# A change to a kernel

A Trainium2 kernel in raw Bass. Each change is traced through the code before it is run; then its result is given, and at the end why.

## The inputs

From the reference program:

~~~python
D_MODEL = 1024
BATCH = 1
SEQ = 1024
DEPTH = 2
DEC_BATCH = 8
DEC_SEQ = 16
PAST_LEN = 1024
CHUNK = 64
Q_BLOCK = 128
N_EVEN = (DEPTH + 1) // 2
N_ODD = DEPTH // 2
DN_ALPHA = (2.0 * DEPTH) ** 0.25
DN_BETA = (8.0 * DEPTH) ** -0.25
LN_EPS = 1e-5
NORM_EPS = 1e-6
ROPE_THETA = 500000.0
MLA_HEADS = 8
MLA_Q_LORA = 256
MLA_KV_LORA = 256
MLA_NOPE = 64
MLA_ROPE = 32
MLA_V = 64
MLA_SCALE = (MLA_NOPE + MLA_ROPE) ** -0.5
RET_HEADS = 8
RET_DK = 64
RET_DV = 64
RET_THETA = 10000.0
GLA_HEADS = 4
GLA_DK = 64
GLA_DV = 128
GLA_LOW_RANK = 16
GLA_GATE_NORM = 16.0
SWA_HEADS = 8
SWA_KV_HEADS = 2
SWA_GROUP = SWA_HEADS // SWA_KV_HEADS
SWA_HD = 64
WINDOW = 128
WINDOW_CHUNKS = WINDOW // CHUNK
SWA_ROT = SWA_HD // 4
SWA_SCALE = SWA_HD ** -0.5
D_FF = 2816
CONV_W = 3
EVEN_SIZES = (MLA_Q_LORA, MLA_KV_LORA, MLA_ROPE, RET_HEADS * RET_DK, RET_HEADS * RET_DK, RET_HEADS * RET_DV, RET_HEADS * RET_DV)
IN_EVEN = sum(EVEN_SIZES)
IN_ODD = sum(ODD_SIZES)
~~~

The reference program's inputs, by name, type and shape:

~~~text
x_prompt: float32 [1, 1024, 1024]
x_sample: float32 [8, 16, 1024]
cache_mla_ckv: float32 [1, 8, 1024, 256]
cache_mla_kpe: float32 [1, 8, 1024, 32]
state_ret: float32 [1, 8, 8, 64, 64]
state_gla: float32 [1, 8, 4, 64, 128]
cache_swa_k: float32 [1, 8, 128, 2, 64]
cache_swa_v: float32 [1, 8, 128, 2, 64]
state_ffn_conv: float32 [2, 8, 2, 5632]
w_in_even: float32 [1, 1024, 2592]
mla_q_norm: float32 [1, 256]
mla_w_uq: float32 [1, 256, 768]
mla_kv_norm: float32 [1, 256]
mla_w_ukv: float32 [1, 256, 1024]
ret_norm: float32 [1, 512]
w_out_even: float32 [1, 1024, 1024]
w_in_odd: float32 [1, 1024, 2320]
gla_w_a2: float32 [1, 16, 256]
gla_b_a: float32 [1, 256]
gla_norm: float32 [1, 512]
swa_sinks: float32 [1, 8]
w_out_odd: float32 [1, 1024, 1024]
ffn_w_up: float32 [2, 1024, 5632]
ffn_conv_w: float32 [2, 3, 5632]
ffn_conv_b: float32 [2, 5632]
ffn_w_down: float32 [2, 2816, 1024]
ln_mix_g: float32 [2, 1024]
ln_mix_b: float32 [2, 1024]
ln_ffn_g: float32 [2, 1024]
ln_ffn_b: float32 [2, 1024]
~~~

## The kernel

This version passes the check below. Parts that the changes do not touch are left out, as marked.

~~~python
from contextlib import contextmanager
import numpy as np
import concourse.bass as bass
from concourse import mybir
F = mybir.dt.float32
R = mybir.dt.float32r
ACT = mybir.ActivationFunctionType
ALU = mybir.AluOpType
AX = mybir.AxisListType
P = 128
D = 1024
KD = D // P
SEQ = 1024
TP = SEQ // P
NT = TP + 1
TOK = NT * P
NB = 8
ST = 16
# ... lines 19 to 21 left out
NORM_EPS = 1e-6
# ... lines 23 to 25 left out
HD = 64
FF = 2816
NJ = FF // P
GRP = 384
# ... lines 30 to 33 left out
        self.eng, self.sem, self.done, self.n, self.i, self.per = eng, sem, 0, 0, None, 0
# ... lines 35 to 39 left out
    def loop(self, count, per):
        self.done, self.n, self.per = self.done + self.n, 0, per
        with self.eng.Fori(0, count) as i:
            self.i = i
            yield i
        assert self.n == per, (str(self.sem), "links in a turn:", self.n)
        self.done, self.n, self.i = self.done + count * per, 0, None
class Ctx:
    def __init__(self, nc, A):
        self.nc, self.A = nc, A
    def sb(self, name, shape, dt=F):
        return self.nc.alloc_sbuf_tensor(name, shape, dt)
    def sem(self, name):
        return self.nc.alloc_semaphore(name=name)
def one(ap, i):
    return ap[bass.ds(i, 1)].squeeze(0)
class Split:
    def __init__(self, c, name, n, width, src, ring=4):
        self.c, self.n, self.width, self.src, self.ring = c, n, width, src, ring
        self.raw = c.sb(name + "_raw", [P, ring, width])
        self.hi = c.sb(name + "_hi", [P, n, width], R)
        self.lo = c.sb(name + "_lo", [P, n, width], R)
        self.ld = [c.sem(f"{name}_loaded{s}") for s in range(ring)]
        self.w_hi = c.sem(name + "_hi_done")
        self.w_split = [c.sem(f"{name}_split_{e}") for e in ("pool", "dve")]
    def load(self, sp, i=0):
        for k in range(self.n):
            sp.wait_ge(self.w_split[k % 2], i * (self.n // 2) + k // 2 + 1)
            sp.dma_start(self.raw[:, k % self.ring, :], self.src(i, k)).then_inc(self.ld[k % self.ring], 16)
    def make_hi(self, act, i=0, ks=None):
        for k in ks or range(self.n):
            act.wait_ge(self.ld[k % self.ring], i * (self.n // self.ring) * 16 + (k // self.ring + 1) * 16)
            self.c.nc.scalar.activation(self.hi[:, k, :], self.raw[:, k % self.ring, :], ACT.Copy).then_inc(self.w_hi, 1)
    def free_slots(self, pool):
        for split in self.w_split:
            pool.sem_inc(split, self.ring // 2)
    def make_lo(self, eng, ops, half, i=0):
        for k in range(half, self.n, 2):
            eng.wait_ge(self.w_hi, i * self.n + k + 1)
            ops.tensor_tensor(self.lo[:, k, :], self.raw[:, k % self.ring, :],
                              self.hi[:, k, :].bitcast(F), ALU.subtract).then_inc(self.w_split[half], 1)
    def wait(self, pe, k, i=0):
        pe.wait_ge(self.w_split[k % 2], i * (self.n // 2) + k // 2 + 1 + self.ring // 2)
def mm3(nc, out, a, b, first, last):
    nc.tensor.matmul(out, a[0], b[0], start=first, stop=False)
    nc.tensor.matmul(out, a[0], b[1], start=False, stop=False)
    return nc.tensor.matmul(out, a[1], b[0], start=False, stop=last)
def project_tile(c, pe, w, t, out, cols, i=0):
    for k in range(KD):
        if t == 0:
            w.wait(pe, k, i)
        xs = slice(t * P, (t + 1) * P)
        last = mm3(c.nc, out, (c.xTh[:, k, xs], c.xTl[:, k, xs]), (w.hi[:, k, cols], w.lo[:, k, cols]),
                   k == 0, k == KD - 1)
    return last
def phase_start(c):
    nc, A = c.nc, c.A
    ld, hi, ms = c.sem("start_loaded"), c.sem("start_hi"), c.sem("start_done")
    raw = c.XM
# ... lines 99 to 121 left out
    nc, A, PS = c.nc, c.A, c.PS
# ... lines 123 to 126 left out
    nrm = c.sb("lat_norm", [P, 512])
    tmp = c.sb("kpe_tmp", [P, GRP])
    prj, ev, tr, tev, kp = (c.sem("lat_" + s) for s in ("projected", "evacuated", "transposed", "latT_ready", "kpe_projected"))
    rs_in, rs_out, nd, ld, outs, dch, ach = (c.sem("lat_" + s) for s in
                                       ("squares", "rstd", "normed", "consts", "stored", "dve", "act"))
# ... lines 132 to 207 left out
    link(nc.vector.tensor_reduce(out=mx, in_=scores, axis=AX.X, op=ALU.max))
    return nc.vector.tensor_scalar(nm, mx, -scale, None, ALU.mult)
def phase_mla_prompt(c, M):
    nc, A, PS = c.nc, c.A, c.PS
# ... lines 212 to 224 left out
    (wvl, wla, wlb, vp, vr, prj, ca, cd, kcp, ap_, ar, sc, nms, ex, tr, ptd, pta, pv, ow, dch) = (c.sem("mla_" + s) for s in names)
# ... lines 226 to 235 left out
    with nc.Block() as block:
# ... lines 237 to 252 left out
        def _(pe):
# ... lines 254 to 261 left out
            with pe.Fori(0, MLA_H // 2) as r:
# ... lines 263 to 298 left out
                def transposes(u):
                    pe.wait_ge(ex, U * r + u + 1)
                    if u:
                        evacuated(u - 1)
                    for b in range(u % TP + 1):
                        last = nc.tensor.transpose(PS[:, 4 + b // 4, tok(b % 4)], Pb[:, u % 2, tok(b)], c.ident[:])
                    last.then_inc(tr, 1)
                def values(u):
                    x, i = u // TP, u % TP
                    pe.wait_ge(ow, U * r + u + 1)
                    for b in range(i + 1):
                        last = nc.tensor.matmul(PS[:, 6, 0:64], PTs[:, u % 2, b, :], V[:, b, bass.ds((2 * r + x) * 64, 64)],
                                                start=b == 0, stop=b == i)
                    last.then_inc(pv, 1)
# ... lines 313 to 375 left out
        def _(dve):
            link = Chain(dve, dch)
            nc.vector.tensor_copy(KTb[64:96, :], M.KT[64:96, 0:SEQ]).then_inc(kcp, 1)
            with link.loop(MLA_H // 2, 78) as r:
                def chunk(x, n):
                    g = CHUNKS[n]
                    dve.wait_ge(prj, 10 * r + 5 * x + n + 1)
                    xs = slice(g * GRP, (g + 1) * GRP)
# ... lines 384 to 415 left out
def phase_mla_sample(c, M):
    nc, A, PS = c.nc, c.A, c.PS
    NK = PAST // P + 1
# ... lines 419 to 430 left out
    (kl0, kl1, ol_, vl, qd, sc, nms, ex, tr, pt, pv, orr, otr, otd, uv, dch) = (c.sem("ms_" + s) for s in names)
    rcd = c.sem("ms_reciprocal")
    kl = (kl0, kl1)
    scored = PS[:, 0:3, :].rearrange("p b n -> p (b n)")[:, 0:NK * P]
# ... lines 435 to 447 left out
    with nc.Block() as block:
# ... lines 449 to 457 left out
        def _(sp):
            sp.dma_start(M.KT[96:97, 0:NB * P], A["mla_own"]).then_inc(ol_, 16)
            def load(b, s):
                sp.dma_start(ckvT[:, s], one(A["c_ckvT"], b)).then_inc(kl[s], 16)
                sp.dma_start(kpeT[s][64:96, 0:PAST], one(A["c_kpeT"], b)).then_inc(kl[s], 16)
# ... lines 463 to 509 left out
        def _(act):
            def step(b, s, now, last1, last2):
                if now:
                    act.wait_ge(nms, b + 1)
                    nc.scalar.activation(Pb[:, s, :], scored, ACT.Exp, bias=nm[:, s:s + 1], scale=MLA_SCALE, accum_out=rs[:, s:s + 1]).then_inc(ex, 1)
                if last1:
                    act.wait_ge(tr, b)
                    nc.scalar.activation(PTs[:, 1 - s, 4:NK, :], PS[:, 4:6, :].rearrange("p b n -> p (b n)")[:, 0:(NK - 4) * P]
                                         .rearrange("p (b n) -> p b n", n=P), ACT.Copy).then_inc(pt, 1)
# ... lines 519 to 526 left out
        def _(dve):
            def prepare(b, s):
# ... lines 529 to 531 left out
                nc.vector.tensor_copy(qpb[64:96, s, :].rearrange("p (h t) -> p h t", h=MLA_H),
                                      M.qpe[64:96, :, bass.ds(b * ST, ST)]).then_inc(qd, 1)
            def step(b, s, now, last1, last2):
                if now:
                    dve.wait_ge(sc, b + 1)
                    nc.vector.tensor_reduce(out=mx[:, s:s + 1], in_=scored, axis=AX.X, op=ALU.max).then_inc(dch, 1)
                    dve.wait_ge(dch, b + 1)
                    nc.vector.tensor_scalar(nm[:, s:s + 1], mx[:, s:s + 1], -MLA_SCALE, None, ALU.mult).then_inc(nms, 1)
                    if not isinstance(b, int) or b + 1 < NB:
                        prepare(b + 1, 1 - s)
                if last2:
                    dve.wait_ge(pv, b - 1)
                    dve.wait_ge(rcd, b - 1)
                    dve.wait_ge(otr, b - 1)
                    nc.vector.tensor_scalar(ol[:], PS[:, 6, 0:256], ri[:, s:s + 1], None, ALU.mult).then_inc(orr, 1)
                if last1:
                    dve.wait_ge(tr, b)
# ... lines 549 to 552 left out
            prepare(0, 0)
            slots(dve, step)
            dve.wait_ge(uv, 1)
            nc.vector.tensor_copy(c.XM[:, TP, 0:512], PS[:, 0, :])
def phase_linear(c, ret, G=None):
    nc, A, PS = c.nc, c.A, c.PS
    tag = "ret" if ret else "gla"
# ... lines 560 to 576 stand in the diff
    vm = c.sb(tag + "_vm", [P, NB, P])
    squares = c.sb(tag + "_squares", [P, NT * P])
    st = c.sb(tag + "_stat", [P, NT * HH])
    nrm = c.sb(tag + "_normw", [P, 512])
    if ret:
# ... lines 582 to 822 stand in the diff
    gaT = c.sb("gaT", [32, TOK])
    wa = c.sb("w_a2", [17, 256])
    g = c.sb("g_log", [P, NT, 256])
    a = c.sb("g_abs", [P, NT, 256])
    names = ("consts", "projected", "gaT_ready", "ones", "logits", "gates", "sums", "sum_read", "steps", "dve", "act", "x")
    (cl, prj, gr, on, lg, gt, su, srd, dn, dch, ach, _) = (c.sem("gate_" + s) for s in names)
    with nc.Block() as block:
        @block.sync
        def _(sp):
            sp.dma_start(wa[:], A["w_a2b"]).then_inc(cl, 16)
            w.load(sp)
            sp.wait_ge(cl, 16)
        @block.gpsimd
        def _(pool):
            w.free_slots(pool)
            w.make_lo(pool, nc.gpsimd, 0)
            nc.gpsimd.memset(gaT[:], 1.0).then_inc(on, 1)
        @block.tensor
        def _(pe):
            for q in range(3):
                xs = slice(q * GRP, (q + 1) * GRP)
                for k in range(KD):
                    w.wait(pe, k)
                    last = mm3(nc, PS[:, q, 0:GRP], (w.hi[:, k, :], w.lo[:, k, :]), (c.xTh[:, k, xs], c.xTl[:, k, xs]), k == 0, k == KD - 1)
                last.then_inc(prj, 1)
            pe.wait_ge(cl, 16)
# ... lines 849 to 867 left out
        def _(act):
            w.make_hi(act)
            act.wait_ge(on, 1)
            for q in range(3):
                act.wait_ge(prj, q + 1)
                nc.scalar.activation(gaT[0:16, q * GRP:(q + 1) * GRP], PS[0:16, q, 0:GRP], ACT.Copy).then_inc(gr, 1)
            act.wait_ge(lg, 1)
            af = a[:].rearrange("p t n -> p (t n)")
            nc.scalar.activation(af, lgp, ACT.Abs).then_inc(ach, 1)
            act.wait_ge(ach, 1)
            nc.scalar.activation(af, af, ACT.Exp, scale=-1.0).then_inc(ach, 1)
# ... lines 879 to 881 left out
            eB = G.eB[:].rearrange("p t n -> p (t n)")
            eN = G.eN[:].rearrange("p t n -> p (t n)")
# ... lines 884 to 902 left out
def phase_swa(c):
    nc, A, PS = c.nc, c.A, c.PS
    W = 384
    NK = NB + 1
    w = Split(c, "swaw", KD, 2 * W, lambda i, k: A["w_swa"][k])
    qk = c.sb("swa_qk", [P, 3, 320])
# ... lines 909 to 917 left out
    ta = c.sb("swa_ta", [P, 5, 16])
    tb = c.sb("swa_tb", [P, 5, 16])
# ... lines 920 to 923 left out
    (cl, chl, prj, qkr, vr, tr, qkT, sc, nms, ex, ptt, ptr, pta, pv, ow, outs, dch, cpy, ko) = (c.sem("swa_" + s) for s in names)
# ... lines 925 to 930 left out
    with nc.Block() as block:
# ... lines 932 to 954 left out
        def _(pe):
            with pe.Fori(0, 2) as i:
                def project(t):
                    xs = slice(t * P, (t + 1) * P)
                    for k in range(KD):
                        if t == 0:
                            w.wait(pe, k)
                        rhs = tuple(part[:, k, bass.ds(i * W, W)] for part in (w.hi, w.lo))
                        last = mm3(nc, PS[:, t % 2, 0:W], (c.xTh[:, k, xs], c.xTl[:, k, xs]), rhs, k == 0, k == KD - 1)
                    last.then_inc(prj, 1)
                def transposes(t):
                    pe.wait_ge(qkr, 9 * i + t + 1)
                    pe.wait_ge(qkT, 9 * i + t + 1)
                    for q in range(2):
                        nc.tensor.transpose(PS[:, 2, q * P:(q + 1) * P], qk[:, t % 3, q * P:(q + 1) * P], c.ident[:])
                    last = nc.tensor.transpose(PS[0:64, 3, 0:P], qk[:, t % 3, 256:320], c.ident[:])
                    last.then_inc(tr, 1)
                def scores(t):
                    pe.wait_ge(qkT, 9 * i + t + 2)
                    for h in range(4):
                        o = PS[:, 4 + h // 2, (h % 2) * 256:(h % 2) * 256 + 256]
                        keys = KT[0:HD + 4, max(t - 1, 0) * P:(t + 1) * P]
                        last = nc.tensor.matmul(o[:, 0:P] if t == 0 else o, QT[0:HD + 4, slot(t), h, :], keys, start=True, stop=True,
                                                skip_group_check=True)
                    last.then_inc(sc, 1)
# ... lines 980 to 989 left out
                def values(t):
                    nb = 1 if t == 0 else 2
                    pe.wait_ge(ptr, UN * i + t + 1)
                    pe.wait_ge(vr, 9 * i + t + 1)
                    for h in range(4):
                        for b in range(nb):
                            last = nc.tensor.matmul(PS[:, 6, h * 64:(h + 1) * 64], PTs[:, t % 2, h * nb + b, :], v[:, t - nb + 1 + b, :],
                                                    start=b == 0, stop=b == nb - 1, skip_group_check=True)
                    last.then_inc(pv, 1)
# ... lines 999 to 1171 left out
        self.ep, self.var, self.std, self.rs, self.nd, self.gd, self.xr = (c.sem(tag + s) for s in names)
# ... lines 1173 to 1206 left out
    nc, A, PS = c.nc, c.A, c.PS
# ... lines 1208 to 1215 left out
    (gl, xl, xu, mt, mh, ml, om, xt, xh, xlo, dch) = (c.sem(tag + s) for s in names)
# ... lines 1217 to 1328 left out
def phase_ffn(c, layer):
    nc, A, PS = c.nc, c.A, c.PS
# ... lines 1331 to 1347 left out
    (cl, la, lb, ld, uh, us, dh, dsp, um, ur, c0, cvd, hl, sk, si, gr, ghd, gs, dm, ad, outs, dch) = (c.sem(tag + s) for s in names)
# ... lines 1349 to 1362 left out
    with nc.Block() as block:
# ... lines 1364 to 1409 left out
        def _(pe):
            def up(j):
                for ab in range(2):
                    pe.wait_ge(us, 2 * j + ab + 1)
                    for q in range(3):
                        ge(pe, ur, 6 * j + 3 * ab + q - 2)
                        xs = slice(q * GRP, (q + 1) * GRP)
# ... lines 1417 to 1478 left out
        def _(dve):
# ... lines 1480 to 1486 left out
            def gate(j):
                dve.wait_ge(si, j + 1)
                dve.wait_ge(cvd, 2 * j + 2)
                ge(dve, gs, j)
                nc.vector.tensor_tensor(gf[:, 0:SEQ], cv[:, 0, 2:US], cv[:, 1, 2:US], ALU.mult)
                new_a, new_b = (cv[:, ab, US:].rearrange("p (b t) -> p b t", b=NB)[:, :, 2:] for ab in range(2))
                nc.vector.tensor_tensor(gf[:, SEQ:].rearrange("p (b t) -> p b t", b=NB), new_a, new_b, ALU.mult).then_inc(gr, 1)
            def add(j, t, par):
# ... lines 1495 to 1518 left out
def phase_ffn_norm(c, layer):
    nc, A, PS = c.nc, c.A, c.PS
# ... lines 1521 to 1524 left out
    (cl, xt, xh, xlo, dch, outs) = (c.sem(tag + s) for s in names)
    dst = A["x1"] if layer == 0 else A["o_y"]
# ... lines 1527 to 1582 left out
def build(nc, A, mask_columns, stages=99):
    c = Ctx(nc, A)
    c.at = mask_columns
    c.xTh = c.sb("xT_hi", [P, KD, TOK], R)
    c.xTl = c.sb("xT_lo", [P, KD, TOK], R)
    c.XM = c.sb("x_or_mix", [P, NT, D])
    c.ident = c.sb("ident", [P, P])
    c.PS = nc.alloc_psum_tensor("psum", [P, 8, 512], F)
# ... lines 1591 to 1618 left out
    if stages > 7:
        with nc.cleanup_on_exit():
            G = Bag()
# ... lines 1622 to 1637 left out
def constants():
    tok = np.arange(P)
# ... lines 1640 to 1643 left out
    tri = (tok[:, None] <= tok[None, :]).astype(np.float32)
# ... lines 1645 to 1654 left out
    for group, members in groups.items():
        rows = max(m[n].shape[0] for n in members)
        parts, at = [], 0
        for n in members:
            full = np.zeros((rows, m[n].shape[1]), np.float32)
            full[:m[n].shape[0]] = m[n]
            cols[n] = at
            at += full.shape[1]
            parts.append(full)
        out[group] = np.concatenate(parts, 1)
    qr = np.zeros((8, 3, 4, P))
    kr = np.zeros((8, NT, P))
    for e in range(2):
        for half in range(2):
            qr[2 * e + half, e] = tok // 64 == half
# ... lines 1670 to 1674 left out
    out["swa_c_rows"] = NEG * (np.arange(NB)[:, None] != np.repeat(np.arange(NB), P)[None, :])
    cos, sin = rope_angles(pos, ROPE, 500000.0)
    out["kpe_tab"] = np.concatenate([cos.T, cos.T, -sin.T, sin.T], 0)
    tiles = lambda a: np.ascontiguousarray(a.reshape(NT, P, -1).transpose(1, 0, 2))
    cos, sin = rope_angles(pos, HD, 10000.0)
    out["ret_cos"] = tiles(np.concatenate([cos, cos], 1))
    out["ret_sin"] = tiles(np.concatenate([-sin, sin], 1))
    cos, sin = rope_angles(pos, HD // 4, 500000.0)
# ... lines 1683 to 1698 stand in the diff
    out = {}
    xs = np.concatenate([f["x_prompt"].reshape(SEQ, D), f["x_sample"].reshape(P, D)])
    out["x_in"] = xs.reshape(NT, P, D)
    out["xT"] = xs.T.reshape(KD, P, TOK).transpose(1, 0, 2).reshape(P, KD * TOK)
    we = f["w_in_even"][0]
    kpe = we[:, 512:544]
    sw = np.concatenate([kpe[:, 16:], kpe[:, :16]], 1)
    out["w_lat"] = np.concatenate([we[:, :512], kpe, sw, kpe, sw], 1).reshape(KD, P, 640)
    parts = [we[:, 544 + 512 * n:544 + 512 * (n + 1)].reshape(D, 4, P) for n in range(4)]
    out["w_ret"] = np.stack(parts, 2).transpose(1, 0, 2, 3).reshape(4, KD, P, 512)
# ... lines 1709 to 1720 left out
    out["state_ret"] = f["state_ret"][0]
# ... lines 1722 to 1758 left out
def returned(o):
# ... lines 1760 to 1763 left out
    kv = []
# ... lines 1765 to 1769 left out
    kp, ks, vp, vs = kv
# ... lines 1771 to 1775 left out
def kernel(**inputs):
# ... lines 1777 to 1781 left out
    A = {n[3:]: nc.dram_tensor(n, a.shape, mybir.dt.from_np(a.dtype), kind="ExternalInput").ap() for n, a in arrays.items()}
    for n, shape in OUTPUTS.items():
        A[n] = nc.dram_tensor(n, shape, F, kind="ExternalOutput").ap()
    A["x1"] = nc.dram_tensor("x_between_layers", (NT, P, D), F, kind="Internal").ap()
# ... lines 1786 to 1788 left out
~~~

## The check

Each version is built for the chip and then run in the instruction-level simulator with its race detector on. The run must end, and the outputs must be finite and agree with the reference within bounds. A version can fail by a data race, a semaphore race, a deadlock, NaN or inf, wrong values, a read of memory that it has not written, or a refusal by the build. The simulator fills memory that was never written with NaN and refuses most reads of bytes that still belong to an earlier tile. The race detector takes semaphore waits and drains, with what follows from them, as order. Queue order serves between TensorE's matmuls and transposes, except in the row-tile case below; on another engine it does not order a compute instruction's write after an earlier compute instruction's read, whatever the distance. It also counts as data races, when nothing orders them, two engines on one PSUM bank and 32-partition quadrant, reads included; two matmuls from different row tiles of one tiling mode into one bank and quadrant; and two Pool instructions in which different Q7 cores both read or both write the same 16 partitions, the cores being counted from each operand's start partition. A wait on an engine's compute instruction covers its earlier compute instructions. Most reads of SBUF or PSUM bytes last written under another tensor's name are refused, padding included.

## Change 1, to the kernel above

~~~diff
--- before.py
+++ after.py
@@ -560,17 +560,17 @@
     DK = P if ret else 64
     HH = 2 if ret else 1
     W = 2 * DK + 2 * P
-    w = Split(c, tag + "w", KD, W, lambda i, k: one(A["w_" + tag], i)[k] if not isinstance(i, int) else A["w_" + tag][i, k])
+    w = Split(c, tag + "w", KD, W, lambda i, k: A["w_" + tag][i, k])
     qk = c.sb(tag + "_qk", [P, 3, 2 * DK])
     vz = c.sb(tag + "_v", [P, 4, HH * P])
-    def values(t):
-        return vz[:, t % 4, :].rearrange("p (b d) -> p b d", d=64)[:, 0::3, :] if ret else vz[:, t % 4, :]
-    sg = c.sb(tag + "_gate", [P, NT, P])
+    base = 512 if ret else 0
+    def values(n):
+        return vz[:, n % 4, :].rearrange("p (b d) -> p b d", d=64)[:, 0::3, :] if ret else vz[:, n % 4, :]
+    sg = c.sb(tag + "_gate", [P, 2, NT, P])
     QK = c.sb(tag + "_qkT", [DK, 3, 2, P])
     PT = c.sb(tag + "_pT", [P, 2, HH, P])
     S = c.sb(tag + "_state", [DK, 3, P])
     tS = c.sb(tag + "_kv", [DK, P])
-    os_ = c.sb(tag + "_o", [P, NT, P])
     S0 = c.sb(tag + "_s0", [DK, NB, P])
     SN = c.sb(tag + "_s1", [DK, NB, P])
     Qm = c.sb(tag + "_qTm", [DK, NB, P])
@@ -582,241 +582,306 @@
         rC = c.sb("ret_cos", [P, NT, HD])
         rS = c.sb("ret_sin", [P, NT, HD])
         rp = c.sb("ret_pow", [P, 2, 4 * 4])
-        rG = c.sb("ret_decay", [P, 4, 2, P])
+        rG = c.sb("ret_decay", [P, 4, 2])
+        blk = c.sb("ret_blocks", [P, P])
         ta = c.sb("ret_ta", [P, 4, HD])
         tb = c.sb("ret_tb", [P, 4, HD])
     else:
         Sc = c.sb("gla_sc", [DK, 2, P])
-    names = ("consts", "projected", "qk_ready", "vg_ready", "transposed", "qkT_ready", "scored", "pT_ready", "kv_done", "state_ready",
-             "pv_done", "o_ready", "stats", "rstd", "turn_done", "vm_ready", "s0_loaded", "stored", "s1_ready", "dve", "act", "qm_zero", "s0_free", "sc_ready")
-    (cl, prj, qkr, vgr, tr, qkT, sc, ptr, kv, sr, pv, orr, sti, sto, td, vmr, s0l, outs, s1r, dch, ach, qz, s0f, scr) = (c.sem(f"{tag}_{s}") for s in names)
+    names = ("consts", "projected", "chunk_used", "qk_ready", "vg_ready", "transposed", "qkT_ready", "scored", "pT_ready", "kv_done", "state_ready",
+             "pv_done", "o_ready", "stats", "rstd", "turn_done", "vm_ready", "s0_loaded", "stored", "s1_ready", "dve", "act", "zeroed", "s0_used", "sc_ready")
+    (cl, prj, cu, qkr, vgr, tr, qkT, sc, ptr, kv, sr, pv, orr, sti, sto, td, vmr, s0l, outs, s1r, dch, ach, qz, s0u, scr) = (c.sem(f"{tag}_{s}") for s in names)
     TURNS = 4
+    TILES = TURNS * NT
     N_OUT = 4 if ret else 2
     tri = c.masks[:, c.at["TRI"]:c.at["TRI"] + P]
     tris = c.masks[:, c.at["TRIS"]:c.at["TRIS"] + P]
     with nc.Block() as block:
         @block.sync
         def _(sp):
+            w.load(sp, 0)
             sp.dma_start(nrm[:], A[tag + "_norm"].partition_broadcast(P)).then_inc(cl, 16)
             if ret:
                 sp.dma_start(rC[:], A["ret_cos"]).then_inc(cl, 16)
                 sp.dma_start(rS[:], A["ret_sin"]).then_inc(cl, 16)
                 sp.dma_start(rp[:], A["ret_pow"]).then_inc(cl, 16)
                 sp.dma_start(rG[:], A["ret_decay"]).then_inc(cl, 16)
-            with sp.Fori(0, TURNS) as i:
-                w.load(sp, i)
-            sp.wait_ge(outs, 16 * N_OUT * TURNS + 1)
+                sp.dma_start(blk[:], A["ret_blocks"]).then_inc(cl, 16)
+            sp.wait_ge(qz, 1)
+            for i in range(TURNS):
+                if i:
+                    sp.wait_ge(s0u, i)
+                if ret:
+                    for h in range(2):
+                        sp.dma_start(S0[64 * h:64 * h + 64, :, 64 * h:64 * h + 64],
+                                     A["state_ret"][:, 2 * i + h].rearrange("b k v -> k b v")).then_inc(s0l, 16)
+                else:
+                    sp.dma_start(S0[:], A["state_gla"][:, i].rearrange("b k v -> k b v")).then_inc(s0l, 16)
+                if i + 1 < TURNS:
+                    w.load(sp, i + 1)
+                sp.wait_ge(sr, 9 * i + 9)
+                if ret:
+                    for h in range(2):
+                        sp.dma_start(A["o_ret_p"][2 * i + h], S[64 * h:64 * h + 64, TP % 3, 64 * h:64 * h + 64]).then_inc(outs, 16)
+                else:
+                    sp.dma_start(A["o_gla_p"][i], S[:, TP % 3, :]).then_inc(outs, 16)
+                sp.wait_ge(s1r, i + 1)
+                if ret:
+                    for h in range(2):
+                        sp.dma_start(A["o_ret_s"][:, 2 * i + h].rearrange("b k v -> k b v"),
+                                     SN[64 * h:64 * h + 64, :, 64 * h:64 * h + 64]).then_inc(outs, 16)
+                else:
+                    sp.dma_start(A["o_gla_s"][:, i].rearrange("b k v -> k b v"), SN[:]).then_inc(outs, 16)
+            sp.wait_ge(outs, 16 * N_OUT * TURNS)
         @block.gpsimd
         def _(pool):
-            for started in (prj, td, s0f, qkT, ptr, orr, outs):
-                pool.sem_inc(started, 1)
+            w.free_slots(pool)
             nc.gpsimd.memset(S0[:], 0.0)
             nc.gpsimd.memset(vz[:], 0.0)
             nc.gpsimd.memset(Qm[:], 0.0).then_inc(qz, 1)
-            w.free_slots(pool)
-            with pool.Fori(0, TURNS) as i:
-                w.make_lo(pool, nc.gpsimd, 0, i)
+            w.make_lo(pool, nc.gpsimd, 0, 0)
+            for i in range(TURNS):
+                if i + 1 < TURNS:
+                    w.make_lo(pool, nc.gpsimd, 0, i + 1)
                 pool.wait_ge(vgr, 9 * i + 9)
                 for b in range(NB):
                     dst = vm[:, b, :].rearrange("p (h d) -> p h d", h=2) if ret else vm[:, b, :]
                     own = c.masks[:, c.at["OWN8"] + b:c.at["OWN8"] + b + 1]
                     own = own.unsqueeze(2).broadcast_to([P, 2, 64]) if ret else own.broadcast_to([P, P])
-                    last = nc.gpsimd.tensor_tensor(dst, values(TP), own, ALU.mult)
+                    last = nc.gpsimd.tensor_tensor(dst, values(9 * i + TP), own, ALU.mult)
                 last.then_inc(vmr, 1)
         @block.tensor
         def _(pe):
-            with pe.Fori(0, TURNS) as i:
-                def transposes(t):
-                    pe.wait_ge(qkr, 9 * i + t + 1)
-                    pe.wait_ge(qkT, 9 * i + t + 1)
-                    for q in range(HH):
-                        last = nc.tensor.transpose(PS[:, 2, q * P:(q + 1) * P], qk[:, t % 3, q * P:(q + 1) * P], c.ident[:])
-                    last.then_inc(tr, 1)
-                def scores(t):
-                    pe.wait_ge(qkT, 9 * i + t + 2)
-                    pe.wait_ge(ptr, 9 * i + t + 1)
-                    for h in range(HH):
-                        r = slice(64 * h, 64 * h + 64)
-                        last = nc.tensor.matmul(PS[:, 3 + h, 0:P], QK[r, t % 3, 1, :], QK[r, t % 3, 0, :], start=True, stop=True)
-                    last.then_inc(sc, 1)
-                    pe.wait_ge(vgr, 9 * i + t + 1)
-                    kt = qk[:, t % 3, DK:2 * DK]
-                    if t < TP:
-                        pe.wait_ge(sr, 9 * i + t + 1 if t else 9 * i + 1)
-                        nc.tensor.matmul(PS[0:DK, 6, 0:P], kt, values(t), start=True, stop=True).then_inc(kv, 1)
+            def project(n):
+                i, t = n // NT, n % NT
+                xs = slice(t * P, (t + 1) * P)
+                if n >= 2:
+                    pe.wait_ge(qkr, n - 1)
+                    pe.wait_ge(vgr, n - 1)
+                for k in range(KD):
+                    if t == 0:
+                        w.wait(pe, k, i)
+                    last = mm3(nc, PS[:, n % 2, 0:W], (c.xTh[:, k, xs], c.xTl[:, k, xs]), (w.hi[:, k, :], w.lo[:, k, :]),
+                               k == 0, k == KD - 1)
+                    if t == TP and k < KD - 1:
+                        last.then_inc(cu, 1)
+                last.then_inc(prj, 1)
+            def transposes(n):
+                pe.wait_ge(qkr, n + 1)
+                if n:
+                    pe.wait_ge(qkT, n)
+                for q in range(HH):
+                    last = nc.tensor.transpose(PS[:, 2, q * P:(q + 1) * P], qk[:, n % 3, q * P:(q + 1) * P], c.ident[:])
+                last.then_inc(tr, 1)
+            def scores(n):
+                i, t = n // NT, n % NT
+                pe.wait_ge(qkT, n + 1)
+                if n:
+                    pe.wait_ge(ptr, n)
+                for h in range(HH):
+                    r = slice(64 * h, 64 * h + 64)
+                    last = nc.tensor.matmul(PS[:, 3 + h, 0:P], QK[r, n % 3, 1, :], QK[r, n % 3, 0, :], start=True, stop=True)
+                last.then_inc(sc, 1)
+                pe.wait_ge(vgr, n + 1)
+                kt = qk[:, n % 3, DK:2 * DK]
+                if t < TP:
+                    pe.wait_ge(sr, n + 1)
+                    nc.tensor.matmul(PS[0:DK, 6, 0:P], kt, values(n), start=True, stop=True).then_inc(kv, 1)
+                else:
+                    pe.wait_ge(vmr, i + 1)
+                    pe.wait_ge(sr, n + 1)
+                    for g in range(2):
+                        last = nc.tensor.matmul(PS[0:DK, 6 + g, :], kt, vm[:, 4 * g:4 * g + 4, :].rearrange("p b v -> p (b v)"),
+                                                start=True, stop=True)
+                    last.then_inc(kv, 1)
+            def outputs(n):
+                i, t = n // NT, n % NT
+                pe.wait_ge(ptr, n + 1)
+                if n:
+                    pe.wait_ge(orr, n)
+                if t < TP:
+                    if ret:
+                        nc.tensor.matmul(PS[:, 5, 0:P], QK[:, n % 3, 0, :], S[:, n % 3, :], start=True, stop=False)
                     else:
-                        pe.wait_ge(vmr, i + 1)
-                        pe.wait_ge(sr, 9 * i + 9)
-                        for g in range(2):
-                            last = nc.tensor.matmul(PS[0:DK, 6 + g, :], kt, vm[:, 4 * g:4 * g + 4, :].rearrange("p b v -> p (b v)"),
-                                                    start=True, stop=True)
-                        last.then_inc(kv, 1)
-                def outputs(t):
-                    pe.wait_ge(ptr, 9 * i + t + 2)
-                    pe.wait_ge(orr, 9 * i + t + 1)
-                    if t < TP:
-                        if ret:
-                            nc.tensor.matmul(PS[:, 5, 0:P], QK[:, t % 3, 0, :], S[:, t % 3, :], start=True, stop=False)
-                        else:
-                            pe.wait_ge(scr, 8 * i + t + 1)
-                            nc.tensor.matmul(PS[:, 5, 0:P], QK[:, t % 3, 0, :], Sc[:, t % 2, :], start=True, stop=False)
-                    else:
-                        pe.wait_ge(s0l, 16 * HH * (i + 1))
-                        for b in range(NB):
-                            nc.tensor.matmul(PS[:, 5, 0:P], Qm[:, b, :], S0[:, b, :], start=b == 0, stop=False)
-                    for h in range(HH):
-                        last = nc.tensor.matmul(PS[:, 5, 0:P], PT[:, t % 2, h, :], vz[:, t % 4, h * P:(h + 1) * P],
-                                                start=False, stop=h == HH - 1)
-                    last.then_inc(pv, 1)
-                for s in range(NT + 3):
-                    if s < NT:
-                        if s >= 2:
-                            pe.wait_ge(qkr, 9 * i + s - 1)
-                            pe.wait_ge(vgr, 9 * i + s - 1)
-                        project_tile(c, pe, w, s, PS[:, s % 2, 0:W], slice(0, W), i).then_inc(prj, 1)
-                    if 0 <= s - 1 < NT:
-                        transposes(s - 1)
-                    if 0 <= s - 2 < NT:
-                        scores(s - 2)
-                    if 0 <= s - 3 < NT:
-                        outputs(s - 3)
+                        pe.wait_ge(scr, TP * i + t + 1)
+                        nc.tensor.matmul(PS[:, 5, 0:P], QK[:, n % 3, 0, :], Sc[:, n % 2, :], start=True, stop=False)
+                else:
+                    pe.wait_ge(s0l, 16 * HH * (i + 1))
+                    for b in range(NB):
+                        nc.tensor.matmul(PS[:, 5, 0:P], Qm[:, b, :], S0[:, b, :], start=b == 0, stop=False)
+                for h in range(HH):
+                    last = nc.tensor.matmul(PS[:, 5, 0:P], PT[:, n % 2, h, :], vz[:, n % 4, h * P:(h + 1) * P],
+                                            start=False, stop=h == HH - 1)
+                last.then_inc(pv, 1)
+            pe.wait_ge(qz, 1)
+            for s in range(TILES + 3):
+                if s < TILES:
+                    project(s)
+                if 0 <= s - 1 < TILES:
+                    transposes(s - 1)
+                if 0 <= s - 2 < TILES:
+                    scores(s - 2)
+                if 0 <= s - 3 < TILES:
+                    outputs(s - 3)
         @block.scalar
         def _(act):
-            act.wait_ge(qz, 1)
-            with act.Fori(0, TURNS) as i:
-                act.wait_ge(prj, 9 * i + 1)
-                w.make_hi(act, i)
-                act.wait_ge(s0f, i + 1)
-                if ret:
-                    for h in range(2):
-                        act.dma_start(S0[64 * h:64 * h + 64, :, 64 * h:64 * h + 64],
-                                      A["state_ret"][:, bass.ds(2 * i + h, 1)].squeeze(1).rearrange("b k v -> k b v")).then_inc(s0l, 16)
-                else:
-                    act.dma_start(S0[:], A["state_gla"][:, bass.ds(i, 1)].squeeze(1).rearrange("b k v -> k b v")).then_inc(s0l, 16)
-                act.wait_ge(td, i + 1)
-                for s in range(NT + 3):
-                    if s < NT:
-                        act.wait_ge(prj, 9 * i + s + 2)
-                        src = PS[:, s % 2, 2 * DK:2 * DK + P]
-                        nc.scalar.activation(values(s), src.rearrange("p (h d) -> p h d", h=2) if ret else src, ACT.Copy)
-                        nc.scalar.activation(sg[:, s, :], PS[:, s % 2, 2 * DK + P:W], ACT.Silu).then_inc(vgr, 1)
-                    if 0 <= s - 1 < NT:
-                        t = s - 1
-                        act.wait_ge(tr, 9 * i + t + 1)
-                        if t == TP:
-                            nc.scalar.activation(Qm[:].rearrange("p b (c t) -> p (b c) t", t=ST)[:, 0::NB + 1, :],
-                                                 PS[0:DK, 2, 0:P].rearrange("p (b t) -> p b t", t=ST), ACT.Copy)
-                        if ret:
-                            nc.scalar.activation(QK[:, t % 3], PS[:, 2, 0:2 * P].rearrange("p (q n) -> p q n", q=2), ACT.Copy).then_inc(qkT, 1)
+            def make_hi(i, ks):
+                for k in ks:
+                    if i:
+                        if k < KD - 1:
+                            act.wait_ge(cu, (KD - 1) * (i - 1) + k + 1)
                         else:
-                            nc.scalar.activation(QK[:, t % 3, 0, :], PS[0:64, 2, 0:P], ACT.Copy)
-                            nc.scalar.activation(QK[:, t % 3, 1, :], PS[64:128, 2, 0:P], ACT.Copy).then_inc(qkT, 1)
-                    if 0 <= s - 3 < NT:
-                        t = s - 3
-                        act.wait_ge(pv, 9 * i + t + 1)
-                        nc.scalar.activation(os_[:, t, :], PS[:, 5, 0:P], ACT.Copy).then_inc(orr, 1)
+                            act.wait_ge(prj, 9 * i)
+                    w.make_hi(act, i, (k,))
+            def finish_stats(i):
                 act.wait_ge(sti, i + 1)
                 nc.scalar.activation(st[:], st[:], ACT.Ln).then_inc(ach, 1)
                 act.wait_ge(ach, i + 1)
                 nc.scalar.activation(st[:], st[:], ACT.Exp, scale=-0.5).then_inc(sto, 1)
-                act.wait_ge(sr, 9 * i + 9)
-                if ret:
-                    for h in range(2):
-                        act.dma_start(one(A["o_ret_p"], 2 * i + h), S[64 * h:64 * h + 64, TP % 3, 64 * h:64 * h + 64]).then_inc(outs, 16)
-                else:
-                    act.dma_start(one(A["o_gla_p"], i), S[:, TP % 3, :]).then_inc(outs, 16)
-                act.wait_ge(s1r, i + 1)
-                if ret:
-                    for h in range(2):
-                        act.dma_start(A["o_ret_s"][:, bass.ds(2 * i + h, 1)].squeeze(1).rearrange("b k v -> k b v"),
-                                      SN[64 * h:64 * h + 64, :, 64 * h:64 * h + 64]).then_inc(outs, 16)
-                else:
-                    act.dma_start(A["o_gla_s"][:, bass.ds(i, 1)].squeeze(1).rearrange("b k v -> k b v"), SN[:]).then_inc(outs, 16)
+            act.wait_ge(qz, 1)
+            make_hi(0, range(KD))
+            for s in range(TILES + 3):
+                nxt = s // NT + 1
+                roll = s % NT == TP and nxt < TURNS
+                if roll:
+                    make_hi(nxt, range(4))
+                if s < TILES:
+                    n, i, t = s, s // NT, s % NT
+                    act.wait_ge(prj, n + 1)
+                    if t == 0 and i >= 2:
+                        act.wait_ge(td, i - 1)
+                    src = PS[:, n % 2, 2 * DK:2 * DK + P]
+                    nc.scalar.activation(values(n), src.rearrange("p (h d) -> p h d", h=2) if ret else src, ACT.Copy)
+                    nc.scalar.activation(sg[:, i % 2, t, :], PS[:, n % 2, 2 * DK + P:W], ACT.Silu).then_inc(vgr, 1)
+                if 0 <= s - 1 < TILES:
+                    n, t = s - 1, (s - 1) % NT
+                    act.wait_ge(tr, n + 1)
+                    if t == TP:
+                        nc.scalar.activation(Qm[:].rearrange("p b (c t) -> p (b c) t", t=ST)[:, 0::NB + 1, :],
+                                             PS[0:DK, 2, 0:P].rearrange("p (b t) -> p b t", t=ST), ACT.Copy)
+                    if ret:
+                        nc.scalar.activation(QK[:, n % 3], PS[:, 2, 0:2 * P].rearrange("p (q n) -> p q n", q=2), ACT.Copy).then_inc(qkT, 1)
+                    else:
+                        nc.scalar.activation(QK[:, n % 3, 0, :], PS[0:64, 2, 0:P], ACT.Copy)
+                        nc.scalar.activation(QK[:, n % 3, 1, :], PS[64:128, 2, 0:P], ACT.Copy).then_inc(qkT, 1)
+                if roll:
+                    make_hi(nxt, range(4, KD))
+                if 0 <= s - 3 < TILES:
+                    n, i, t = s - 3, (s - 3) // NT, (s - 3) % NT
+                    act.wait_ge(pv, n + 1)
+                    nc.scalar.activation(c.XM[:, t, base + P * i:base + P * (i + 1)], PS[:, 5, 0:P], ACT.Copy).then_inc(orr, 1)
+                if s >= NT + 4 and (s - 4) % NT == 0:
+                    finish_stats((s - 4) // NT - 1)
+            finish_stats(TURNS - 1)
         @block.vector
         def _(dve):
             link = Chain(dve, dch)
-            dve.wait_ge(cl, 80 if ret else 16)
-            with link.loop(TURNS, 55 if ret else 42) as i:
-                w.make_lo(dve, nc.vector, 1, i)
-                hs = lambda ap: ap.unsqueeze(1).broadcast_to([P, 4, ap.shape[-1]])
-                def rotate(t):
-                    dve.wait_ge(vgr, 9 * i + t + 1)
+            hs = lambda ap: ap.unsqueeze(1).broadcast_to([P, 4, ap.shape[-1]])
+            def make_lo(i, ks):
+                for k in ks:
+                    dve.wait_ge(w.w_hi, i * KD + k + 1)
+                    nc.vector.tensor_tensor(w.lo[:, k, :], w.raw[:, k % w.ring, :], w.hi[:, k, :].bitcast(F),
+                                            ALU.subtract).then_inc(w.w_split[1], 1)
+            def rotate(n):
+                i, t = n // NT, n % NT
+                dve.wait_ge(vgr, n + 1)
+                if ret:
+                    src = PS[:, n % 2, 0:256].rearrange("p (h d) -> p h d", h=4)
+                    nc.vector.tensor_tensor(ta[:], src, hs(rC[:, t, :]), ALU.mult)
+                    nc.vector.tensor_tensor(tb[:, :, 0:32], src[:, :, 32:64], hs(rS[:, t, 0:32]), ALU.mult)
+                    link(nc.vector.tensor_tensor(tb[:, :, 32:64], src[:, :, 0:32], hs(rS[:, t, 32:64]), ALU.mult))
+                    link(nc.vector.tensor_tensor(ta[:], ta[:], tb[:], ALU.add))
+                    pw = rp[:, t // TP, 4 * i:4 * i + 4].unsqueeze(2).broadcast_to([P, 4, HD])
+                    link(nc.vector.tensor_tensor(qk[:, n % 3, :].rearrange("p (h d) -> p h d", h=4), ta[:], pw, ALU.mult))
+                    dve.sem_inc(qkr, 1)
+                else:
+                    nc.vector.scalar_tensor_tensor(qk[:, n % 3, 0:64], PS[:, n % 2, 0:64], 64 ** -0.5,
+                                                   G.eB[:, t, 64 * i:64 * i + 64], ALU.mult, ALU.mult)
+                    nc.vector.tensor_tensor(qk[:, n % 3, 64:128], PS[:, n % 2, 64:128], G.eN[:, t, 64 * i:64 * i + 64],
+                                            ALU.mult).then_inc(qkr, 1)
+            def mask_and_state(n):
+                i, t = n // NT, n % NT
+                dve.wait_ge(sc, n + 1)
+                m = (tris if t == TP else tri).unsqueeze(1).broadcast_to([P, HH, P])
+                nc.vector.tensor_tensor(PT[:, n % 2], PS[:, 3:3 + HH, 0:P], m, ALU.mult).then_inc(ptr, 1)
+                if t < TP:
+                    if not ret:
+                        d = i * 24 + 3 * t
+                        nc.vector.tensor_scalar(Sc[:, n % 2, :], S[:, n % 3, :], G.dec[:, d:d + 1], None, ALU.mult).then_inc(scr, 1)
+                    dve.wait_ge(kv, n + 1)
+                    if t == 1 and i:
+                        dve.wait_ge(outs, 16 * N_OUT * (i - 1) + 16 * HH)
                     if ret:
-                        src = PS[:, t % 2, 0:256].rearrange("p (h d) -> p h d", h=4)
-                        nc.vector.tensor_tensor(ta[:], src, hs(rC[:, t, :]), ALU.mult)
-                        nc.vector.tensor_tensor(tb[:, :, 0:32], src[:, :, 32:64], hs(rS[:, t, 0:32]), ALU.mult)
-                        link(nc.vector.tensor_tensor(tb[:, :, 32:64], src[:, :, 0:32], hs(rS[:, t, 32:64]), ALU.mult))
-                        link(nc.vector.tensor_tensor(ta[:], ta[:], tb[:], ALU.add))
-                        pw = rp[:, t // TP, bass.ds(4 * i, 4)].unsqueeze(2).broadcast_to([P, 4, HD])
-                        link(nc.vector.tensor_tensor(qk[:, t % 3, :].rearrange("p (h d) -> p h d", h=4), ta[:], pw, ALU.mult))
-                        dve.sem_inc(qkr, 1)
+                        link(nc.vector.tensor_tensor(tS[:], PS[:, 6, 0:P], S[:, n % 3, :], ALU.add))
+                        link(nc.vector.scalar_tensor_tensor(S[:, (n + 1) % 3, :], tS[:], rG[:, i, 0:1], blk[:], ALU.mult, ALU.mult))
                     else:
-                        nc.vector.scalar_tensor_tensor(qk[:, t % 3, 0:64], PS[:, t % 2, 0:64], 64 ** -0.5,
-                                                       G.eB[:, t, bass.ds(64 * i, 64)], ALU.mult, ALU.mult)
-                        link(nc.vector.tensor_tensor(qk[:, t % 3, 64:128], PS[:, t % 2, 64:128],
-                                                G.eN[:, t, bass.ds(64 * i, 64)], ALU.mult))
-                        dve.sem_inc(qkr, 1)
-                def scale_state(t):
-                    link(nc.vector.tensor_scalar(Sc[:, t % 2, :], S[:, t % 3, :], G.dec[:, bass.ds(i * 24 + 3 * t, 1)], None, ALU.mult))
-                    dve.sem_inc(scr, 1)
-                def mask_and_state(t):
-                    dve.wait_ge(sc, 9 * i + t + 1)
-                    m = (tris if t == TP else tri).unsqueeze(1).broadcast_to([P, HH, P])
-                    nc.vector.tensor_tensor(PT[:, t % 2], PS[:, 3:3 + HH, 0:P], m, ALU.mult).then_inc(ptr, 1)
-                    if t < TP:
-                        if not ret:
-                            scale_state(t)
-                        dve.wait_ge(kv, 9 * i + t + 1)
-                        if ret:
-                            link(nc.vector.tensor_tensor(tS[:], PS[:, 6, 0:P], S[:, t % 3, :], ALU.add))
-                            link(nc.vector.tensor_tensor(S[:, (t + 1) % 3, :], tS[:], rG[:, bass.ds(i, 1), 0, :].squeeze(1), ALU.mult))
-                        else:
-                            link(nc.vector.tensor_scalar(tS[:], PS[0:DK, 6, 0:P], G.dec[:, bass.ds(i * 24 + 3 * t + 1, 1)], None, ALU.mult))
-                            link(nc.vector.scalar_tensor_tensor(S[:, (t + 1) % 3, :], S[:, t % 3, :], G.dec[:, bass.ds(i * 24 + 3 * t + 2, 1)],
-                                                                tS[:], ALU.mult, ALU.add))
+                        link(nc.vector.tensor_scalar(tS[:], PS[0:DK, 6, 0:P], G.dec[:, d + 1:d + 2], None, ALU.mult))
+                        link(nc.vector.scalar_tensor_tensor(S[:, (n + 1) % 3, :], S[:, n % 3, :], G.dec[:, d + 2:d + 3],
+                                                            tS[:], ALU.mult, ALU.add))
+                    dve.sem_inc(sr, 1)
+                else:
+                    dve.wait_ge(kv, n + 1)
+                    dve.wait_ge(s0l, 16 * HH * (i + 1))
+                    if i:
+                        dve.wait_ge(outs, 16 * N_OUT * i)
+                    link(nc.vector.tensor_tensor(SN[:].rearrange("p b v -> p (b v)"), PS[0:DK, 6:8, :].rearrange("p b n -> p (b n)"),
+                                                 S0[:].rearrange("p b v -> p (b v)"), ALU.add))
+                    if i + 1 < TURNS:
+                        link(nc.vector.memset(S[:, 0, :], 0.0))
                         dve.sem_inc(sr, 1)
+                    if ret:
+                        full, g = SN[:].rearrange("p b v -> p (b v)"), rG[:, i, 1:2]
+                        nc.vector.tensor_scalar(full, full, g, None, ALU.mult).then_inc(s1r, 1)
                     else:
-                        dve.wait_ge(kv, 9 * i + 9)
-                        dve.wait_ge(s0l, 16 * HH * (i + 1))
-                        dve.wait_ge(outs, 16 * N_OUT * i + 1)
-                        link(nc.vector.tensor_tensor(SN[:].rearrange("p b v -> p (b v)"), PS[0:DK, 6:8, :].rearrange("p b n -> p (b n)"),
-                                                     S0[:].rearrange("p b v -> p (b v)"), ALU.add))
-                        if ret:
-                            g = rG[:, bass.ds(i, 1), 1, :].broadcast_to([P, NB, P])
-                        else:
-                            g = G.decs[:, bass.ds(NB * i, NB)].unsqueeze(2).broadcast_to([DK, NB, P])
-                        link(nc.vector.tensor_tensor(SN[:], SN[:], g, ALU.mult))
-                        dve.sem_inc(s1r, 1)
-                        dve.wait_ge(pv, 9 * i + 9)
-                        dve.sem_inc(s0f, 1)
-                dve.wait_ge(outs, 16 * N_OUT * i + 1)
-                link(nc.vector.memset(S[:, 0, :], 0.0))
-                dve.sem_inc(sr, 1)
-                for s in range(NT + 2):
-                    if s < NT:
-                        rotate(s)
-                    if s >= 2:
-                        mask_and_state(s - 2)
-                dve.wait_ge(orr, 9 * i + 9 + 1)
-                o = os_[:].rearrange("p t (h d) -> p (t h) d", h=HH)
-                dv = P // HH
-                stb = st[:].unsqueeze(2).broadcast_to([P, NT * HH, dv])
+                        g = G.decs[:, NB * i:NB * i + NB].unsqueeze(2).broadcast_to([DK, NB, P])
+                        nc.vector.tensor_tensor(SN[:], SN[:], g, ALU.mult).then_inc(s1r, 1)
+            dv = P // HH
+            stb = st[:].rearrange("p (t h) -> p t h", h=HH).unsqueeze(3).broadcast_to([P, NT, HH, dv])
+            big = squares[:].rearrange("p (t h d) -> p t h d", h=HH, d=dv)
+            def turn_out(i):
+                return c.XM[:, :, base + P * i:base + P * (i + 1)]
+            def centre(i):
+                dve.wait_ge(orr, 9 * i + 9)
+                dve.wait_ge(pv, 9 * i + 9)
+                dve.sem_inc(s0u, 1)
+                o = turn_out(i).rearrange("p t (h d) -> p t h d", h=HH)
                 if ret:
                     link(nc.vector.tensor_reduce(out=st[:], in_=o, axis=AX.X, op=ALU.add))
                     link(nc.vector.tensor_scalar(st[:], st[:], -1.0 / dv, None, ALU.mult))
                     link(nc.vector.tensor_tensor(o, o, stb, ALU.add))
-                big = squares[:].rearrange("p (h d) -> p h d", d=dv)
+            def spread(i):
+                o = turn_out(i).rearrange("p t (h d) -> p t h d", h=HH)
                 link(nc.vector.tensor_tensor(big, o, o, ALU.mult))
                 link(nc.vector.tensor_reduce(out=st[:], in_=big, axis=AX.X, op=ALU.add))
-                link(nc.vector.tensor_scalar(st[:], st[:], 1.0 / dv, NORM_EPS, ALU.mult, ALU.add))
-                dve.sem_inc(sti, 1)
+                nc.vector.tensor_scalar(st[:], st[:], 1.0 / dv, NORM_EPS, ALU.mult, ALU.add).then_inc(sti, 1)
+            def gate(i):
                 dve.wait_ge(sto, i + 1)
-                link(nc.vector.tensor_tensor(o, o, stb, ALU.mult))
-                nw = nrm[:, bass.ds(P * i, P)].unsqueeze(1).broadcast_to([P, NT, P])
-                link(nc.vector.tensor_tensor(os_[:], os_[:], nw, ALU.mult))
-                base = 512 if ret else 0
-                link(nc.vector.tensor_tensor(c.XM[:, :, bass.ds(P * i + base, P)], os_[:], sg[:], ALU.mult))
-                dve.sem_inc(td, 1)
+                o = turn_out(i)
+                oh = o.rearrange("p t (h d) -> p t h d", h=HH)
+                nw = nrm[:, P * i:P * (i + 1)].unsqueeze(1).broadcast_to([P, NT, P])
+                link(nc.vector.tensor_tensor(oh, oh, stb, ALU.mult))
+                link(nc.vector.tensor_tensor(o, o, nw, ALU.mult))
+                nc.vector.tensor_tensor(o, o, sg[:, i % 2], ALU.mult).then_inc(td, 1)
+            nc.vector.memset(S[:, 0, :], 0.0).then_inc(sr, 1)
+            make_lo(0, range(1, KD, 2))
+            dve.wait_ge(cl, 96 if ret else 16)
+            for s in range(TILES + 2):
+                nxt = s // NT + 1
+                roll = s % NT == TP and nxt < TURNS
+                if roll:
+                    make_lo(nxt, (1, 3))
+                if s < TILES:
+                    rotate(s)
+                if s >= 2:
+                    mask_and_state(s - 2)
+                if roll:
+                    make_lo(nxt, (5, 7))
+                if s >= NT + 3:
+                    i, p = (s - 3) // NT - 1, (s - 3) % NT
+                    if p < 3:
+                        (centre, spread, gate)[p](i)
+            for part in (centre, spread, gate):
+                part(TURNS - 1)
 def phase_gates(c, G):
     nc, A, PS = c.nc, c.A, c.PS
     w = Split(c, "wga", KD, P, lambda i, k: A["w_ga"][k])
@@ -1683,16 +1748,17 @@
     out["swa_tab"] = tiles(np.concatenate([cos, cos, -sin, sin], 1))
     gamma = np.log(1.0 - 2.0 ** (-5.0 - np.arange(8)))
     pw = np.zeros((P, 2, 4, 4))
-    gd = np.zeros((P, 4, 2, P))
+    gd = np.zeros((P, 4, 2))
     for kind, (local, length) in enumerate(((tok, P), (tok % ST, ST))):
         for pair in range(4):
             for h in range(2):
                 g = gamma[2 * pair + h]
                 pw[:, kind, pair, h] = np.exp(g * (local + 1))
                 pw[:, kind, pair, 2 + h] = np.exp(-g * (local + 1)) * HD ** -0.5
-                gd[64 * h:64 * h + 64, pair, kind, 64 * h:64 * h + 64] = np.exp(g * length)
+                gd[64 * h:64 * h + 64, pair, kind] = np.exp(g * length)
     out["ret_pow"] = pw.reshape(P, 2, 16)
     out["ret_decay"] = gd
+    out["ret_blocks"] = (tok[:, None] // 64 == tok[None, :] // 64)
     return {n: np.ascontiguousarray(a, dtype=np.float32) for n, a in out.items()}, cols
 def layout(x):
     f = {n: np.asarray(a) for n, a in x.items()}
~~~

### Trace

1. Hunks in order.
- Top: `w` source becomes a plain index. `sg` gains a 2-turn axis, `os_` goes, `values(n)` uses `n % 4`.
- Constants: `rG` shrinks to [P,4,2], `blk` is new; semaphores `cu` and `s0u` replace `s0f`.
- SP queue: loads weights, S0 and constants, and now also stores S and SN on `outs`.
- Pool: `free_slots` first, memsets, `make_lo` for turn i+1 ahead.
- PE: one stream of 36 tiles, banks 0-7 as before.
- ACT: `make_hi` rolled at tile 8, outputs go to `c.XM`.
- DVE: rolled `make_lo`, S/SN updates with new `outs` waits, norm in `c.XM`.
- Host: `ret_decay` reduced, `ret_blocks` added.

2. Space. `sg` grows by 9*128*4 = 4608 B and `os_` frees 4608 B; `rG` falls from 4096 to 32 B and `blk` adds 512 B. The total does not grow.

3. Weight ring. Can the turn-1 load overwrite raw slot 0 early? `load` k=0, i=1 waits `w_split[0]` >= 5, which is 2 free credits plus lo of k=0,2,4; slot 0 last held k=4. The hi write for k<7 waits `cu` >= 7*(i-1)+k+1, and PE adds 7 per turn at `t == TP`; k=7 waits `prj` >= 9*i. Lo writers wait `w_hi`, which follows those waits. The overwrite is ordered.

4. Deadlock at the roll, s=8. ACT runs hi 0..3, needing `cu` from project(8), which waits `qkr` and `vgr` >= 7; both are met by step 7. DVE does lo 1,3, Pool lo 0,2, which lets raw 4..7 load. ACT then does tile 8's `vgr`, transposes(7), hi 4..7 (`prj` >= 9). DVE rotate(8) needs `vgr` 9, issued before hi 4..7. Pool reaches `vgr` 9 after its lo 6, and PE needs `vmr` 1 only at step 10. No cycle there.

5. `sr` counts. The first memset gives 1, turn 0 adds 8 (9), and the tile-8 memset makes 10. scores(8) waits 9, scores(9) waits 10. Turn 3 ends at 1+32+3 = 36, and SP waits 9*3+9 = 36. The last turn closes.

6. Rotating buffers. `qk[n%3]`: rotate(n) waits `vgr` n+1, hence project(n), which follows scores(n-3) on PE. `vz[n%4]`: ACT waits `prj` n+1, after outputs(n-4). `PT[n%2]`: `sc` n+1 follows outputs(n-2). `S[(n+1)%3]` is read by outputs(n-2) at step n+1, before scores(n). Does the gla `Sc` read of S slot 0 precede the unlinked memset's completion? `sc` 1 follows `qkr` 1, an increment on a later DVE instruction, so it is covered.

7. PSUM. Banks 0/1: project(n) waits `qkr` and `vgr` n-1. Bank 2: `qkT` n. Banks 3/4: `ptr` n. Bank 5: `orr` n. Banks 6/7: DVE's SN add is linked before the `sr` increment that admits scores(9). Each is guarded.

8. Norm tail. Turn 0: centre at DVE s=12 waits `orr` 9, given by ACT s=11. spread at s=13 feeds `sti`, and ACT's `finish_stats(0)` at s=13 comes after its `vgr` 14, so rotate(13) is not blocked. gate at s=14 waits `sto`. `sg[:, i % 2]` is rewritten in turn 2 after `td` >= 1. The reduce takes `o` as [P,9,2,64] into `st` [P,18]; element counts agree at 18, and whether the builder compares shapes is not shown.

9. S0. SP waits `s0u` >= i, raised after `pv` 9i+9; the other reader, the SN add, precedes it on DVE and is linked. Both head DMAs are awaited at the full 32*(i+1). This one is sound.

10. The stores on `outs`. For ret, SP at turn 0 waits `sr` >= 9 and issues two S stores (+16 each), then waits `s1r` >= 1 and issues two SN stores (+16 each) on the same semaphore, with no wait on `outs` in between. DVE at n=10 runs `dve.wait_ge(outs, 16 * N_OUT * (i - 1) + 16 * HH)`, that is 32. Meant: both S stores have finished reading S slot 2 (TP%3 = 2), which t=1 overwrites through `S[:, (n + 1) % 3, :]`.

11. Can other increments make that 32? `s1r` 1 is raised in mask_and_state(8), two tiles before n=10 on DVE, so the SN stores can already be in flight. All four DMAs add to `outs`; 32 can be reached from SN increments with an S store unfinished. The Trainium skill's DMA page says completion is not FIFO per issuing engine, and that two in-flight DMAs sharing one semaphore can let an intermediate count pass early. Being on the SP queue therefore does not close it, and no other wait ties DVE to those stores.

12. The second wait. DVE at tile 8 of turn 1 waits `outs` >= 16*4*1 = 64 before rewriting SN. SP issues turn 1's S stores at `sr` >= 18, raised at t=7 of turn 1, before that wait. Their increments go to the same `outs`. In the removed code, ACT issued its stores after `sti`, past DVE's `outs` wait, so only complete sets were counted; that ordering went with the move to SP. For gla, thresholds 16 and 32 have the same form with single stores.

13. Masks and values. `blk` multiplied by `rG[:, i, 0:1]` gives the old block-diagonal decay. SN's off-diagonal blocks now hold scaled finite values, but only diagonal blocks are stored. The `cl` wait is 96 for six loads. Values agree.

14. Weighing. Arithmetic, rings and progress close. The open fault is the shared `outs` semaphore, where the wait for 32 can be met by a different set of DMA increments. In simulated timing the stores probably finish long before, so the values would be right, but the race detector should report the ambiguous wait. The same looseness also leaves the S overwrite unordered with its store, a data race behind it. A shape refusal of the reduce is a smaller risk. The forecast is a semaphore race on `outs`.

Verdict before the run: it fails with a semaphore race (chance of passing: 17 in 100).

### Result

The version failed with a semaphore race.

~~~text
SemaphoreRace: DVE (I-5035) waits for semaphore $125 ret_stored >= 32, which can be met by SP (I-2714) (incremented it to 16), SP (I-2715) (incremented it to 32) and also by SP (I-2717) (incremented it to 48), SP (I-2718) (incremented it to 64): on hardware the wait may pass after either.
~~~

## Trying a fix

Steps 10 to 12 found it: $125 `ret_stored` is `outs`; SP I-2714 and I-2715 are the S stores behind 32, I-2717 and I-2718 the SN stores. Each set must land before SP issues the next, which also cures gla.

~~~diff
--- before.py
+++ after.py
@@ -626,4 +626,5 @@
                 else:
                     sp.dma_start(A["o_gla_p"][i], S[:, TP % 3, :]).then_inc(outs, 16)
+                sp.wait_ge(outs, 16 * N_OUT * i + 16 * HH)
                 sp.wait_ge(s1r, i + 1)
                 if ret:
@@ -633,5 +634,5 @@
                 else:
                     sp.dma_start(A["o_gla_s"][:, i].rearrange("b k v -> k b v"), SN[:]).then_inc(outs, 16)
-            sp.wait_ge(outs, 16 * N_OUT * TURNS)
+                sp.wait_ge(outs, 16 * N_OUT * (i + 1))
         @block.gpsimd
         def _(pool):
~~~

For ret, SP now waits for 32, 64, 96 and so on, so every uncounted increment is ordered after those DVE counts; gla gets 16, 32, 48. The last turn's wait equals the removed final one. SP waits only for stores it has issued, so no cycle arises, and no space or semaphore is added. The remaining risk is a later fault in the norm tail, such as the reduce shapes of step 8, which this message may have hidden. Chance of passing: 85 in 100.

The patched version passed the check.

The pass shows that with both waits in SP the race at 32 is gone, and that none is reported at 64 or at gla's 16 and 32; neither wait was run alone, and the patched version was not run on a chip. The patch cures it with the new semaphore counts kept. It gives up the overlap of S stores with SN stores, and of SN stores with the next turn's `S0` load and the weight load queued behind it on SP. That each set must land before the next is issued is this patch's choice: separate semaphores for the S stores and the SN stores would also meet the rule.

## Why change 1 failed

The rule for these stores is that an uncounted increment must come after the wait or after the increments that the wait counts; the DMA page of the Trainium skill warns of two DMAs in flight on one semaphore. Before the change, ACT issued each turn's stores after `sti`, behind DVE's `outs` waits for all earlier turns, and those waits counted whole turns. The changed wait for 32 counts only turn 0's S stores, and turn 0's SN stores on the same semaphore come after neither that wait nor the S stores' increments.

A chip could give wrong results: the wait guards S slot 2, rewritten at tile 10, so an unfinished `o_ret_p` store could send new state (not run).

The trace in hindsight. The forecast was right, and by the true cause. Steps 10 and 11 decided it. Recounted: the `sr` totals 9, 10, 18 and 36, slot 2 written at tiles 7 and 10, and the thresholds 32 and 64. Step 12's wait for 64 is not in the message. Step 8's doubt over the reduce shapes is settled, since the patched version keeps those lines and passes. Step 14's guess that the failing version's values would be right in simulated timing is not settled by the runs. Step 9 slips by a turn in one index: `s0u` reaches i after `pv` 9i, and 9i+9 belongs to i+1; its finding stands.

To carry over. When stores move to another queue or earlier in a turn, or a wait comes to count only some of them, recheck each wait on their shared completion semaphore: a store that the wait does not count must have its increment ordered after the wait or after the increments that the wait counts.
